# A change to a kernel

A Trainium2 kernel in Tile. Each change is traced through the code before it is run; then its result is given, and at the end why.

## The inputs

From the reference program:

~~~python
D_MODEL = 1024
BATCH = 1
SEQ = 256
DEPTH = 2
F32 = jnp.float32
GRID_W = 64
CTX_LEN = 256
EPS = 1e-6
LRU_WIDTH = D_MODEL // 2
LRU_BLOCKS = 8
LRU_BLOCK = LRU_WIDTH // LRU_BLOCKS
LRU_C = 8.0
CONV_W = 4
CONV_PAD = (2, 1)
GLA_HEADS = 4
GLA_DK = 64
GLA_DV = 128
GLA_KEY = GLA_HEADS * GLA_DK
GLA_VAL = GLA_HEADS * GLA_DV
GLA_RANK = 16
GLA_TAU = 16.0
GLA_CHUNK = 64
MIX_WIDTH = LRU_WIDTH + GLA_VAL
EVEN_SPLITS = (LRU_WIDTH, LRU_WIDTH, GLA_KEY, GLA_KEY, GLA_VAL, GLA_VAL, GLA_RANK, GLA_RANK)
EVEN_IN = sum(EVEN_SPLITS)
ATT_HEADS = 8
KV_HEADS = 2
Q_PER_KV = ATT_HEADS // KV_HEADS
HEAD_DIM = 128
ROPE_THETA = 10000.0
Q_BLOCK = 128
QKV_SPLITS = (ATT_HEADS * HEAD_DIM, KV_HEADS * HEAD_DIM, KV_HEADS * HEAD_DIM)
QKV_WIDTH = sum(QKV_SPLITS)
N_GROUPS = 4
EXPERTS_PER_GROUP = 4
N_EXPERTS = N_GROUPS * EXPERTS_PER_GROUP
EXPERT_HIDDEN = 512
TOP_K = 2
kernel_name = "hybrid_rglru_gla_gqa_hmoe_dit"
~~~

The reference program's inputs, by name, type and shape:

~~~text
x: float32 [1, 256, 1024]
c: float32 [1, 1024]
ctx: float32 [1, 256, 1024]
c_ctx: float32 [1024]
norm1: float32 [2, 1024]
norm2: float32 [2, 1024]
w_ada: float32 [2, 1024, 6144]
b_ada: float32 [2, 6144]
ev_w_in: float32 [1, 1024, 2592]
ev_conv_w: float32 [1, 4, 512]
ev_conv_b: float32 [1, 512]
ev_lru_wa: float32 [1, 2, 8, 64, 64]
ev_lru_ba: float32 [1, 2, 512]
ev_lru_wi: float32 [1, 2, 8, 64, 64]
ev_lru_bi: float32 [1, 2, 512]
ev_lru_lam: float32 [1, 2, 512]
ev_gla_wg: float32 [1, 2, 16, 256]
ev_gla_bg: float32 [1, 2, 256]
ev_gla_norm: float32 [1, 128]
ev_w_out: float32 [1, 1024, 1024]
od_w_qkv: float32 [1, 1024, 1536]
od_q_norm: float32 [1, 128]
od_k_norm: float32 [1, 128]
od_w_o: float32 [1, 1024, 1024]
moe_wg: float32 [2, 1024, 4]
moe_bg: float32 [2, 4]
moe_we: float32 [2, 1024, 16]
moe_be: float32 [2, 16]
moe_w1: float32 [2, 16, 1024, 512]
moe_w3: float32 [2, 16, 1024, 512]
moe_w2: float32 [2, 16, 512, 1024]
~~~

## The kernel

This version passes the check below. Parts that the changes do not touch are left out, as marked.

~~~python
from contextlib import ExitStack
import numpy as np
import concourse.bass as bass
import concourse.tile as tile
from concourse import mybir
from concourse._compat import with_exitstack
from concourse.masks import make_identity
F32 = mybir.dt.float32
F32R = mybir.dt.float32r
BF16 = mybir.dt.bfloat16
I32 = mybir.dt.int32
AF = mybir.ActivationFunctionType
# ... lines 13 to 16 left out
P = 128
# ... lines 18 to 20 left out
EPS = 1e-6
NE = 16
NU = 12
BIG = 8
SEQ = (0, 8, 1, 2, 9, 3, 4, 10, 5, 6, 7, 11)
# ... lines 26 to 92 left out
ZY = 1
# ... lines 94 to 113 left out
        self.tc, self.engine, self.on = tc, engine, False
# ... lines 115 to 123 left out
def backbone(ctx, tc, I, out):
# ... lines 125 to 128 left out
        for e, nm in ((act, "a"), (dve, "d"), (pool, "g"), (pe, "p"), (sp, "s")):
            e.on = nm in names
    const = ctx.enter_context(tc.tile_pool(name="const", bufs=1))
    rt = ctx.enter_context(tc.tile_pool(name="rt", bufs=1))
    raw_p = ctx.enter_context(tc.tile_pool(name="raw", bufs=N_RAW))
    split_p = ctx.enter_context(tc.tile_pool(name="split", bufs=N_SPLIT))
    acc_p = ctx.enter_context(tc.tile_pool(name="acc", bufs=N_ACC, space=PSUM))
    aux_p = ctx.enter_context(tc.tile_pool(name="aux", bufs=3, space=PSUM))
    ada_p = ctx.enter_context(tc.tile_pool(name="ada", bufs=1, space=PSUM))
    dram = ctx.enter_context(tc.tile_pool(name="dram", bufs=1, space=DRAM))
    def acc():
        return acc_p.tile([P, 512], F32, tag="acc", name="acc")
# ... lines 141 to 143 left out
    slots = [(split_p, ("hi", "lo"))] * N_ADA + [(raw_p, "raw")] * N_RAW
# ... lines 145 to 181 left out
                r = Pair(*(pl.tile([P, 1024], F32R, tag=t, name="raw").bitcast(F32) for t in tag))
# ... lines 183 to 190 left out
                r = pl.tile([P, 2048], F32, tag=tag, name="raw")
# ... lines 192 to 277 left out
        where.update((key, n) for n, (key, _) in enumerate(order))
# ... lines 279 to 301 left out
    ident = const.tile([P, P], F32, name="ident")
# ... lines 303 to 313 left out
    act.activation(ce, cv, AF.Exp, scale=-1.0)
# ... lines 315 to 323 left out
    def rsqrt(dst, ssum, n, scale):
        v = const.tile([P, n], F32, tag="rs_v", name="rs_v", bufs=3)
        dve.tensor_scalar(v, ssum, scale, EPS, op0=ALU.mult, op1=ALU.add)
        rsqrt_of(dst, v, n)
    def rsqrt_of(dst, v, n):
        t = const.tile([P, n], F32, tag="rs_t", name="rs_t", bufs=3)
        pool.tensor_tensor(dst, v, half_neg[:, 0:n], op=ALU.pow)
        dve.tensor_tensor(t, dst, dst, op=ALU.mult)
        dve.scalar_tensor_tensor(t, t, -0.5, v, op0=ALU.mult, op1=ALU.mult)
        dve.scalar_tensor_tensor(dst, t, 1.5, dst, op0=ALU.add, op1=ALU.mult)
# ... lines 334 to 336 left out
            ada_ps["ps"] = ada_p.tile([P, 512], F32, tag="ada", name="ada")
        ps, b = ada_ps["ps"], 3 * l + j
# ... lines 339 to 351 left out
        for _ in range(min(n, len(ada_todo))):
# ... lines 353 to 362 left out
            ad0_ps[n] = ada_p.tile([P, 512], F32, tag="ada", name="ad0")
# ... lines 364 to 371 left out
        ps = []
# ... lines 373 to 386 left out
        ps = aux()
# ... lines 388 to 433 left out
    def split(src, on_act=True):
        hi = split_p.tile([P, 1024], F32R, tag="hi", name="whi")
        lo = split_p.tile([P, 1024], F32R, tag="lo", name="wlo")
# ... lines 437 to 454 left out
        pe.matmul(ps, a[0], b[0], start=first, stop=False)
        pe.matmul(ps, a[0], b[1], start=False, stop=False)
        pe.matmul(ps, a[1], b[0], start=False, stop=last)
# ... lines 458 to 466 left out
    def unit_cols(name, b, hT, done, tokens_still, tiles=range(4), halves=(0, 1), after=None, on_act=True,
# ... lines 468 to 470 left out
        if by_tile:
            parts = []
            for h in halves:
                raw = feed((name, b, h))
# ... lines 475 to 486 left out
        for n, h in enumerate(halves):
            raw = feed((name, b, h))
# ... lines 489 to 506 left out
    def norm_T(hp, wide):
        ss = hp.tile([P, 4], F32, name="ss1")
        rs = hp.tile([P, 4], F32, name="rs1")
# ... lines 510 to 516 left out
            jk = split_p.tile([P, D], F32R, tag="hi", name="jk")
# ... lines 518 to 527 left out
        ps, rows = aux(), tmp("rows")
# ... lines 529 to 558 left out
    def first_unit(hT, parts, done):
# ... lines 560 to 566 left out
            x, y = raws[n // 2][:, n % 2 * 1024:(n % 2 + 1) * 1024], split_p.tile([P, 1024], F32R, tag="hi", name="whi")
# ... lines 568 to 570 left out
            y = split_p.tile([P, 1024], F32R, tag="lo", name="wlo")
# ... lines 572 to 590 left out
        x, hi = weights_hi(0)
# ... lines 592 to 594 left out
        for n in range(3):
# ... lines 596 to 600 left out
            x, hi = weights_hi(n + 1)
# ... lines 602 to 670 left out
        for nm, m, c, b in (("A2", n2, 0, 3 * l + 2), ("B2", mod[l], 2, 3 * l + 1)):
# ... lines 672 to 679 left out
        ps = aux()
# ... lines 681 to 684 left out
        ps = aux()
# ... lines 686 to 696 left out
    def route(l, NT, tmp, stream, h2_of, router):
# ... lines 698 to 700 left out
        pl = ada_p.tile([P, 512], F32, tag="ada", name="pl") if l else acc()
# ... lines 702 to 776 left out
        def scale(t):
            rss[t] = rt.tile([P, 1], F32, tag=f"r2{t}", name="r2")
            rsqrt_of(rss[t], ssq[:, t0 + t, 1:2], 1)
        def tile_(t, late=False):
            i = stream(t)
            if l:
                for h in range(2):
                    sl = slice(h * 512, (h + 1) * 512)
                    x = xres[:, t0 + t, sl].rearrange("q (p k) -> q p k", k=4)
                    hi, lo = (v[:, t, sl].rearrange("q (k p) -> q p k", k=4) for v in h2_of(t))
# ... lines 787 to 814 left out
        R.tile, R.logits, R.scale, R.halves_0 = tile_, both, scale, halves_0
        R.finish = lambda early=None: route_end(R, l, NT, early)
        return R
    def route_end(R, l, NT, early=None):
# ... lines 819 to 857 left out
        def units(counts):
            cf, rank, cap = (rt.tile([P, NE], F32, tag=nm, name=nm) for nm in ("cf", "rank", "cap"))
            R.unit, R.half = (rt.tile([P, NE], F32, name=nm) for nm in ("unit", "half"))
            big = square_of(aux()[:, 0:NE * NE])
            dve.tensor_tensor(cf, counts, cfb, op=ALU.add)
            ci, cj = (cf.unsqueeze(d).to_broadcast([P, NE, NE]) for d in (2, 1))
            dve.tensor_tensor(big, cj, ci, op=ALU.is_gt)
            dve.tensor_reduce(rank, big, axis=AX.X, op=ALU.add)
            dve.tensor_scalar(cap, rank, float(BIG), None, op0=ALU.is_ge)
            dve.tensor_scalar(R.half, rank, float(BIG + 4), None, op0=ALU.is_ge)
            dve.tensor_scalar(cap, cap, -float(P // 2), float(P), op0=ALU.mult, op1=ALU.add)
            dve.scalar_tensor_tensor(R.unit, R.half, -4.0, rank, op0=ALU.mult, op1=ALU.add)
            R.rank = rank
            return cap
        def experts():
            big, of = square_of(aux()[:, 0:NE * NE]), rt.tile([P, NE], F32, tag="of", name="of")
# ... lines 874 to 902 left out
        def to_units():
# ... lines 904 to 914 left out
            small = split_p.tile([P, 1024], F32R, tag="hi", name="oh").bitcast(BF16)
# ... lines 916 to 943 left out
            def weights_of():
# ... lines 945 to 952 left out
                dve.tensor_tensor(vw_, m.unsqueeze(2).to_broadcast([P, NK, 3, NU]),
                                  part.unsqueeze(3).to_broadcast([P, NK, 3, NU]), op=ALU.mult)
# ... lines 955 to 960 left out
            slots_ = [pk[:, k * NT:(k + 1) * NT].unsqueeze(2) for k in range(2)]
            return ix, weights_of, (slots_, [m[:, k * NT:(k + 1) * NT] for k in range(2)])
        def prepare(room=None):
# ... lines 964 to 970 left out
            if l == 0:
                at = R.Mf.rearrange("p t g e -> p t (g e)")
                dve.tensor_tensor(at, pos, cap.unsqueeze(1).to_broadcast([P, NT, NE]), op=ALU.subtract)
            for k in range(2):
# ... lines 975 to 977 left out
                row = rt.tile([P, NT], F32, tag=f"dst{k}", name=f"dst{k}")
                dve.tensor_scalar(row, tid[:, 0:NT], float(k * NTK), None, op0=ALU.add)
                w_ = row, wq[k].rearrange("p t o -> p (t o)"), tid[:, 0:NT]
                for n, x in zip((1, 2, 0), w_):
                    dve.tensor_tensor(v[:, :, n, :], M[k], x.unsqueeze(2).to_broadcast([P, NT, NE]), op=ALU.mult)
                R.vals.append(v)
        def tables(base, nm):
            ps, ne = aux(), R.vals[0].shape[3]
            for n in range(2 * NT):
                t, k = n // 2, n % 2
                oh = rt.tile([P, P], F32, tag="oh", name="oh", bufs=N_OH)
                dve.tensor_scalar(oh, iota, float(base), R.pk[k][:, t, :], op0=ALU.add, op1=ALU.is_equal)
                pe.matmul(ps[:, 0:3 * ne], oh, R.vals[k][:, t].rearrange("p a e -> p (a e)"),
                          start=(n == 0), stop=(n == 2 * NT - 1))
            w = rt.tile([P, ne], F32, tag=nm + "w", name=nm + "w")
            ix = rt.tile([P, 2 * ne], I32, tag=nm + "i", name=nm + "i")
            far = rt.tile([P, 2 * ne], F32, tag=nm + "f", name=nm + "f")
# ... lines 995 to 1002 left out
    def gather(l, dst, idx):
        n = h2d[l].shape[0]
        pool.indirect_dma_start(out=dst, out_offset=None, in_=h2d[l],
# ... lines 1006 to 1011 left out
    def spare(l, wk, d4, e, jx, jw, nb=2, c2=None):
# ... lines 1013 to 1021 left out
        for hf in range(2):
            ps = aux()
            for kk in range(4):
                k = 4 * hf + kk
                pe.transpose(ps[:, kk * P:(kk + 1) * P], xg[:, k * P:(k + 1) * P], ident)
            if c2 is None:
                act.activation(xT[:, hf * 512:(hf + 1) * 512], ps, AF.Copy)
# ... lines 1029 to 1034 left out
        for m in range(4):
            ps = aux()
            for n, w in enumerate((I["w1"], I["w3"])):
# ... lines 1038 to 1049 left out
            sl = wk.tile([P, 512], F32, tag="sl", name="slv", bufs=nb)
            act.activation(sl[:, 0:P], ps[:, 0:P], AF.Silu)
            dve.tensor_tensor(he[:, m, :], sl[:, 0:P], ps[:, P:2 * P], op=ALU.mult)
        ps = aux()
        for k in range(4):
            pe.transpose(ps[:, k * P:(k + 1) * P], he[:, k, :], ident)
        hT = wk.tile([P, 512], F32, tag="sl", name="hTv", bufs=nb)
        act.activation(hT, ps, AF.Copy)
        y = d4("yv")
        for m in range(4):
            wt = d4("wv")
            src = I["w2"][l, bass.ds(e, 1)].rearrange("o (k p) n -> (o p) k n", p=P)
# ... lines 1062 to 1066 left out
            act.activation(y[:, m * 256:(m + 1) * 256], ps[:, 0:256], AF.Copy, scale=cw)
        scatter(l, ci[:, 1:2], y)
    pa = ExitStack()
    hp = pa.enter_context(tc.tile_pool(name="hp", bufs=1))
    tp = pa.enter_context(tc.tile_pool(name="tp", bufs=N_TMP0))
    wp = pa.enter_context(tc.tile_pool(name="wp", bufs=N_WIDE))
    raw2_p = ctx.enter_context(tc.tile_pool(name="raw2", bufs=N_RAW2, side="right", reuse_waits="tile"))
    def tmp(name="t"):
        return tp.tile([P, 512], F32, tag="t", name=name)
    def wide(name="w"):
        if name in IN_B.split():
            return raw2_p.tile([P, 2048], F32, tag="raw", name=name).rearrange("p (m n) -> p m n", m=4)
        return wp.tile([P, 4, 512], F32, tag="w", name=name)
    pcol = hp.tile([P, 4, 12], F32, name="pcol")
    sp.dma_start(pcol, I["pcol"])
    for t in range(4):
        src = I["ctx"] if t < 2 else I["x"]
        sp.dma_start(xres[:, t, :], src[(t % 2) * P:(t % 2 + 1) * P, :])
    hb = hp.tile([P, 4, 4], F32, name="hb")
    dve.tensor_scalar(hb, pcol[:, :, 5:9], 0.5, None, op0=ALU.mult)
# ... lines 1087 to 1089 left out
    act.activation(e_, e_, AF.Exp, scale=-1.0)
# ... lines 1091 to 1104 left out
    slots += [(raw2_p, "raw")] * N_RAW2
# ... lines 1106 to 1108 left out
    def take_xa(m, ps):
        act.activation(xa[:, m, :], ps, AF.Copy)
# ... lines 1111 to 1117 left out
    def lru(d):
        th, a, b, q = (wide(n + str(d)) for n in ("th", "a", "b", "q"))
        for m in range(4):
            blk = slice(m * P, (m + 1) * P)
# ... lines 1122 to 1124 left out
            act.activation(th[:, m, :], pr, AF.Tanh, scale=0.5, bias=hb[:, m, d:d + 1])
            act.activation(b[:, m, :], pi, AF.Tanh, scale=0.5, bias=hb[:, m, 2 + d:3 + d])
            act.activation(a[:, m, :], th[:, m, :], AF.Exp, scale=nsp4[:, m, d:d + 1], bias=nsp4[:, m, d:d + 1])
            act.activation(th[:, m, :], th[:, m, :], AF.Tanh, scale=sp4[:, m, d:d + 1], bias=sp4[:, m, d:d + 1])
# ... lines 1129 to 1131 left out
        act.activation(q, q, AF.Sqrt, scale=0.25)
        for m in range(4):
# ... lines 1134 to 1137 left out
            else:
                for s, init in ((0, 0.0), (256, h[:, 0:1])):
                    sl = slice(s, s + 256)
# ... lines 1141 to 1148 left out
    sp.dma_start(gbc, I["gbc"])
    gnb = hp.tile([P, P], F32, name="gnb")
    sp.dma_start(gnb, I["gnb"])
    msk = hp.tile([P, 2, P], I32, name="msk")
    sp.dma_start(msk, I["gmask"])
    wlr = hp.tile([P, KD, 32], F32, name="wlr")
    sp.dma_start(wlr, I["w_lr"])
    wg4 = tmp("wg4")
    sp.dma_start(wg4, I["wg4"])
    lru(0)
    z_todo = list(range(8))
    def zeros(at):
# ... lines 1161 to 1165 left out
        for _ in range(n):
            i = z_todo.pop(0)
            (act, pool)[Z_Q].dma_start(yd[0][i * P:(i + 1) * P, :].rearrange("p (c n) -> p c n", n=512),
                                       zero.unsqueeze(1).to_broadcast([P, 2, 512]))
    zeros(0)
    qk = wide("qk")
    def take_qk(m, ps):
        with tc.high_priority():
            act.activation(qk[:, m, :], ps, AF.Copy)
    pin("qk")
# ... lines 1176 to 1185 left out
    act.activation(lrp, plr, AF.Copy)
    az, mz = wide("az"), wide("mz")
    for n in range(4):
# ... lines 1189 to 1191 left out
        bias = gbc[:, d, ct:ct + 1]
        act.activation(az[:, n, :], pz, AF.Abs, bias=bias)
        dve.tensor_scalar(mz[:, n, :], pz, bias, 0.0, op0=ALU.add, op1=ALU.min)
    act.activation(az, az, AF.Exp, scale=-1.0)
    act.activation(az, az, AF.Ln, bias=1.0)
# ... lines 1197 to 1201 left out
    for n in range(4):
        r = slice(None) if n < 2 else slice(None, None, -1)
        dve.tensor_tensor(mz[:, n, :], mz[:, n, :], az[:, n, :], op=ALU.subtract)
# ... lines 1205 to 1208 left out
    for d in range(2):
        dd = slice(2 * d, 2 * d + 2)
        g4 = g[:, dd, :].rearrange("p n (c i) -> p (n c) i", i=CH)
        last = g4[:, :, CH - 1:CH] if d == 0 else g4[:, :, 0:1]
        dve.tensor_tensor(kd[:, dd, :].rearrange("p n (c i) -> p (n c) i", i=CH), g4,
                          last.to_broadcast([P, 16, CH]), op=ALU.subtract)
        act.activation(kd[:, dd, :], kd[:, dd, :], AF.Exp, scale=-1.0 / 16)
        act.activation(dec[:, dd, :], last.rearrange("p (n c) o -> p n (c o)", n=2), AF.Exp, scale=1.0 / 16)
        dve.tensor_tensor(kd[:, dd, :], kd[:, dd, :], qk[:, 2:4, :], op=ALU.mult)
        act.activation(kg[:, dd, :], g[:, dd, :], AF.Exp, scale=-1.0 / 16)
        pool.tensor_tensor(kg[:, dd, :], kg[:, dd, :], qk[:, 2:4, :], op=ALU.mult)
        act.activation(qg[:, dd, :], g[:, dd, :], AF.Exp, scale=1.0 / 16)
        dve.scalar_tensor_tensor(qg[:, dd, :], qg[:, dd, :], 0.125, qk[:, 0:2, :], op0=ALU.mult, op1=ALU.mult)
    zeros(1)
    vt = wide("v")
    def take_v(m, ps):
        with tc.high_priority():
            act.activation(vt[:, m, :], ps, AF.Copy)
# ... lines 1227 to 1230 left out
    for n in range(4):
        ps = aux()
        for t in range(4):
            pe.transpose(ps[:, t * P:(t + 1) * P], kd[:, n, t * P:(t + 1) * P], ident)
        act.activation(kdT[:, n, :], ps, AF.Copy)
    S = {}
    for d in range(2):
        seq = list(range(8)) if d == 0 else [3, 2, 1, 0, 7, 6, 5, 4]
        for ct in range(2):
            n4 = 2 * d + ct
            dsb = [aux(), aux()]
            for c in seq[:-1]:
                pr, t = c % 2, c // 2
                row = slice(pr * CH, (pr + 1) * CH)
# ... lines 1245 to 1262 left out
    def take_r(m, ps):
        th = sg[:, m, :]
        act.activation(th, ps, AF.Tanh, scale=0.5)
        dve.scalar_tensor_tensor(th, th, 1.0, ps, op0=ALU.add, op1=ALU.mult)
        th3 = th.rearrange("p (h e) -> p h e", h=4)
        dve.scalar_tensor_tensor(th3, th3, 0.5, gnb.unsqueeze(1).to_broadcast([P, 4, P]),
# ... lines 1269 to 1275 left out
    half = [slice(pr * CH, (pr + 1) * CH) for pr in range(2)]
    for tpr in range(2):
        at = {}
        for d in range(2):
            ps = [aux(), aux()]
            for ti in range(2):
                tok = slice((2 * tpr + ti) * P, (2 * tpr + ti + 1) * P)
# ... lines 1283 to 1293 left out
            for pr in range(2):
# ... lines 1295 to 1297 left out
                if not G_HALF:
                    dve.copy_predicated(av, msk[:, d:d + 1, :].to_broadcast([P, 4, P]), pv)
                else:
                    for cp, hc in enumerate(half):
                        dve.copy_predicated(av[hc, :, hc], msk[hc, d:d + 1, hc].to_broadcast([CH, 4, CH]),
# ... lines 1303 to 1305 left out
        ps = [aux(), aux()]
        for ti in range(2):
            t = 2 * tpr + ti
            for ct in range(2):
                reg = slice((2 * ti + ct) * P, (2 * ti + ct + 1) * P)
# ... lines 1311 to 1323 left out
        for pr in range(2):
            o, jk = ob[:, 2 * tpr + pr, :], tmp("jk")
            act.activation(o, ps[pr], AF.Copy)
            for ti in range(2):
                for ct in range(2):
                    reg = slice((2 * ti + ct) * P, (2 * ti + ct + 1) * P)
                    n = (2 * tpr + ti) * 4 + 2 * ct + pr
                    act.activation(jk[:, 0:P], o[:, reg], AF.Square, accum_out=oss[:, n:n + 1])
    rsqrt(ors, oss, 16, 1.0 / P)
# ... lines 1333 to 1335 left out
    for t in range(4):
        for h in range(4):
            n = 4 * t + h
            ct, pr = h // 2, h % 2
            reg = slice((2 * (t % 2) + ct) * P, (2 * (t % 2) + ct + 1) * P)
            hs_ = slice(h * P, (h + 1) * P)
            dve.scalar_tensor_tensor(yb[:, t, hs_], ob[:, 2 * (t // 2) + pr, reg], ors[:, n:n + 1],
                                     sg[:, t, hs_], op0=ALU.mult, op1=ALU.mult)
# ... lines 1344 to 1347 left out
    def take_ga(m, ps):
        x2, x3 = tmp("ga2"), tmp("ga3")
        act.activation(x2, ps, AF.Square)
        dve.tensor_scalar(x2, x2, 0.044715, 1.0, op0=ALU.mult, op1=ALU.add)
        dve.tensor_tensor(x3, x2, ps, op=ALU.mult)
        act.activation(x3, x3, AF.Tanh, scale=GELU_C)
        dve.scalar_tensor_tensor(x3, x3, 1.0, ps, op0=ALU.add, op1=ALU.mult)
        dve.scalar_tensor_tensor(ya[:, m, :], x3, 0.5, ya[:, m, :], op0=ALU.mult, op1=ALU.mult)
    unit_cols("w_in", 4, hT, take_ga, False, after=ada_in)
    for b in range(4):
        ps = aux()
        for t in range(4):
            pe.transpose(ps[:, t * P:(t + 1) * P], yb[:, t, b * P:(b + 1) * P], ident)
        act.activation(mhi[:, 4 + b, :], ps, AF.Copy)
        dve.tensor_tensor(mlo[:, 4 + b, :], ps, mhi[:, 4 + b, :].bitcast(F32), op=ALU.subtract)
    for m in range(4):
        act.activation(mhi[:, m, :], ya[:, m, :], AF.Copy)
        dve.tensor_tensor(mlo[:, m, :], ya[:, m, :], mhi[:, m, :].bitcast(F32), op=ALU.subtract)
    pin("mix")
    load_router()
    for t in range(4):
        src = I["ctx"] if t < 2 else I["x"]
# ... lines 1370 to 1384 left out
    for n in range(2):
        def add_res(t, ps, n=n):
            y = tmp("y")
            sl = slice(n * 512, (n + 1) * 512)
# ... lines 1389 to 1391 left out
            if n == 1:
                if t == LATE_T:
                    late_h2[0](1)
                R.scale(t)
# ... lines 1396 to 1409 left out
    if N_SP0:
        more_slots(split_p, N_SP0, ("hi", "lo"))
# ... lines 1412 to 1416 left out
    xh_p = ctx.enter_context(tc.tile_pool(name="xh", bufs=2, reuse_waits="tile"))
    parts_p = pm.enter_context(tc.tile_pool(name="parts", bufs=N_PARTS, reuse_waits="tile"))
# ... lines 1419 to 1423 left out
    xg01 = parts_p.tile([P, 2048], F32, tag="raw", name="xg01")
    act.activation(xg01.rearrange("p (n s) -> p n s", s=P), iota.unsqueeze(1).to_broadcast([P, 16, P]), AF.Copy, scale=0.0)
    xs, hs = {}, {}
# ... lines 1427 to 1454 left out
    def prep_x(i):
        xg = xgs.pop(i)
        two = SEQ[i] >= BIG
        xh = xh_p.tile([P, KD, P], F32 if two else F32R, tag="xh", name="xf" if two else "xh")
        xl = None if two else xh_p.tile([P, KD, P], F32R, tag="xl", name="xl")
        for hf in range(2):
            ps = aux()
            for kk in range(4):
                k = 4 * hf + kk
                pe.transpose(ps[:, kk * P:(kk + 1) * P], xg[:, k * P:(k + 1) * P], ident)
            a = xh[:, 4 * hf:4 * hf + 4, :].rearrange("p k n -> p (k n)")
            act.activation(a, ps, AF.Copy)
            if not two:
                b = xl[:, 4 * hf:4 * hf + 4, :].rearrange("p k n -> p (k n)")
                dve.tensor_tensor(b, ps, a.bitcast(F32), op=ALU.subtract)
        xs[i] = xh, xl
    def halves(ps, lhsT, raws, sl, first, last):
        for o in range(2):
            c = slice(o * (P // 2), (o + 1) * (P // 2))
# ... lines 1474 to 1491 left out
    def hidden(i, n, h):
        if h == 0:
            hs[i, n] = acc()
        xh, xl = xs[i]
        if SEQ[i] >= BIG:
            raws = [feed((n, 0, i, o, h)) for o in range(2)]
            for kk in range(4):
                k = 4 * h + kk
                halves(hs[i, n], xh[:, k, :], raws, slice(kk * 512, (kk + 1) * 512), k == 0, k == KD - 1)
            return
        for q, wh, wl in quarters(i, n, h):
            for kk in range(2):
                k = 4 * h + 2 * q + kk
                mm3(hs[i, n], (xh[:, k, :], xl[:, k, :]), [x[:, kk * 512:(kk + 1) * 512] for x in (wh, wl)],
# ... lines 1506 to 1509 left out
    def last_tokens(i):
        u = slice(SEQ[i], SEQ[i] + 1)
# ... lines 1512 to 1520 left out
    def turn_last(i):
        ps = aux()
        for t in range(4):
            pe.transpose(ps[:, t * P:(t + 1) * P], last_ow[:, (i - NU + N_LAST) * 512 + t * P:][:, 0:P], ident)
        act.activation(back[i - NU], ps, AF.Copy)
# ... lines 1526 to 1550 left out
    if CAP:
        state["cap"] = where["w_qkv", 2, 0] + CAP - 1 - KA0
    def get_parts():
        state["cap"] = len(order)
        for t in F_ORDER:
            if t < N_PARTS:
                pt = parts_p.tile([P, 2048], F32, tag="raw", name="pt")
                parts[t] = fetch_moe(0, {"ya": pt[:, 0:D], "yb": pt[:, D:2 * D]}.get, t, 4)
            else:
                parts[t] = fetch_moe(0, d4, t, 4)
    def merge(t):
        ya, yb = parts[t]
        dve.tensor_tensor(ya, ya, yb, op=ALU.add)
        for n in range(2):
            sl = slice(n * 512, (n + 1) * 512)
# ... lines 1566 to 1569 left out
    state["lo"] = dve
    for e in range(NU):
        two = SEQ[e] >= BIG
# ... lines 1573 to 1577 left out
        sl = wk.tile([P, 512], F32, tag="sl", name="sl")
        act.activation(sl, hs[e, 0], AF.Silu)
# ... lines 1580 to 1582 left out
        with high_if(HE):
            dve.tensor_tensor(he.rearrange("q k p -> q p k"), sl.rearrange("q (p k) -> q p k", k=4),
                              hs[e, 1].rearrange("q (p k) -> q p k", k=4), op=ALU.mult)
        if e + 1 < NU:
            hidden(e + 1, 0, 0)
        ps = aux()
        for k in range(4):
            pe.transpose(ps[:, k * P:(k + 1) * P], he[:, k, :], ident)
        hh = wk.tile([P, 512], F32 if two else F32R, tag="hh", name="hf" if two else "hh")
        if not two:
            hl = wk.tile([P, 512], F32R, tag="hl", name="hl")
        with high_if(HE):
            act.activation(hh, ps, AF.Copy)
            if not two:
                dve.tensor_tensor(hl, ps, hh.bitcast(F32), op=ALU.subtract)
# ... lines 1598 to 1602 left out
        py = [acc(), acc()]
        for h in range(2):
            if two:
                raws = [feed((2, 0, e, o, h)) for o in range(2)]
                for n in range(2):
                    for kk in range(2):
                        k = 2 * h + kk
                        halves(py[n], hh[:, k * P:(k + 1) * P], raws,
                               slice(kk * D + n * 512, kk * D + (n + 1) * 512), k == 0, k == 3)
            else:
                for q, wh, wl in quarters(e, 2, h):
                    k = 2 * h + q
                    ks = slice(k * P, (k + 1) * P)
                    for n in range(2):
                        ws = slice(n * 512, (n + 1) * 512)
# ... lines 1618 to 1632 left out
        if e >= NU - N_LAST:
            yh, yl = last_y[e] = [wk.tile([P, D], F32R, tag="d4", name="yl", bufs=N_D4) for _ in range(2)]
            for n in range(2):
                sl = slice(n * 512, (n + 1) * 512)
                act.activation(yh[:, sl], py[n], AF.Copy, scale=wgt[:, SEQ[e]:SEQ[e] + 1])
                dve.scalar_tensor_tensor(yl[:, sl], py[n], wgt[:, SEQ[e]:SEQ[e] + 1], yh[:, sl].bitcast(F32),
                                         op0=ALU.mult, op1=ALU.subtract)
        else:
            y = d4("y")
            for n in range(2):
                act.activation(y[:, n * 512:(n + 1) * 512], py[n], AF.Copy, scale=wgt[:, SEQ[e]:SEQ[e] + 1])
            scatter(0, ix[:, NU + SEQ[e]:NU + SEQ[e] + 1], y)
    def finish_moe(t):
        for n in range(2):
            sl = slice(n * 512, (n + 1) * 512)
# ... lines 1648 to 1655 left out
            square(t, n, wk.tile([P, 512], F32, tag=("sl", "he")[n], name="jk"))
    A1, B1 = A1B1
    hs1 = [{}, {}]
    def norm1(s, tiles, xn_of, v_of):
        xn = {}
        for t in tiles:
            rs = rt.tile([P, 1], F32, tag=f"r1{t}", name="r1")
            rsqrt_of(rs, ssq[:, t, 1:2], 1)
            xn[t] = xn_of(t)
            if s in XN_ACT:
                act.activation(xn[t], xres[:, t, :], AF.Copy, scale=rs)
            elif s in XN_POOL:
                pool.tensor_scalar(xn[t], xres[:, t, :], rs, None, op0=ALU.mult)
            else:
                dve.tensor_scalar(xn[t], xres[:, t, :], rs, None, op0=ALU.mult)
        for k2 in range(0, KD, 2):
            ps = aux()
            for k in (k2, k2 + 1):
                for n, t in enumerate(tiles):
                    c = 256 * (k - k2) + n * P
                    pe.transpose(ps[:, c:c + P], xn[t][:, k * P:(k + 1) * P], ident)
            for k in (k2, k2 + 1):
                v = v_of()
                if s in N1_ACT:
                    act.activation(v, ps[:, 256 * (k - k2):256 * (k - k2) + 256], AF.Identity,
                                   scale=A1[:, k, s:s + 1], bias=B1[:, k, s:s + 1])
# ... lines 1682 to 1684 left out
                for n, t in enumerate(tiles):
                    hi, lo = (x[t][:, k, :] for x in hs1)
                    act.activation(hi, v[:, n * P:(n + 1) * P], AF.Copy)
                    (pool if (s, k % 2) in LO_POOL else dve).tensor_tensor(
                        lo, v[:, n * P:(n + 1) * P], hi.bitcast(F32), op=ALU.subtract)
    hi_ = ExitStack()
    if FIN_HIGH:
        hi_.enter_context(tc.high_priority())
    pin("fin")
    finish_moe(0)
    finish_moe(1)
    ada_go(KA0)
    if GATE:
        state["one"] = wk.tile([P, 512], F32, tag=("sl", "he")[GATE - 1], name="one")[:, 0:1]
        act.activation(state["one"], ones, AF.Copy)
    for t in range(2):
        for n in range(2):
            hs1[n][t] = xh_p.tile([P, KD, P], F32R, tag=("xh", "xl")[n], name="h1")
    norm1(1, (0, 1), lambda t: parts[t][0], lambda: wk.tile([P, 256], F32, tag="v", name="v", bufs=N_V))
    if FIN_HIGH == 1:
        hi_.close()
    finish_moe(2)
    finish_moe(3)
    hi_.close()
    ada_go(KA)
    pm.close()
    pb = ExitStack()
# ... lines 1712 to 1721 stand in the diff
        for t in (2, 3):
            hs1[n][t] = h[:, :, (t - 2) * P:(t - 1) * P]
    raw4_p = ctx.enter_context(tc.tile_pool(name="raw4", bufs=N_RAW4, side="right", reuse_waits="tile"))
    pin("n10")
    norm1(0, (2, 3), lambda t: xp.tile([P, D], F32, tag="xn", name="xn"),
          lambda: xp.tile([P, 256], F32, tag="v", name="v"))
    class Tokens:
        def __init__(self, tiles):
            self.tiles = tiles
# ... lines 1731 to 1736 stand in the diff
    p2 = ExitStack()
# ... lines 1738 to 1769 stand in the diff
        return [pl.tile(shape, F32R, name=name + x) for x in "hl"]
    def put(dst, src, at=lambda x: x):
        hi = at(dst[0])
        act.activation(hi, src, AF.Copy)
        if len(dst) == 2:
            dve.tensor_tensor(at(dst[1]), src, hi.bitcast(F32), op=ALU.subtract)
    def mm(ps, a, b, first=True, last=True):
        if len(a) == 2:
            mm3(ps, a, b, first, last)
        else:
            pe.matmul(ps, a[0], b[0], start=first, stop=last)
    kT = parts_of(hp2, [P, 2, 512], "kT", S3)
# ... lines 1782 to 1793 stand in the diff
            more_slots(xh_p, 2, ("xh", "xl"))
        if R4_AT == n:
            more_slots(raw4_p, N_RAW4)
    slots_at(0)
    state["high"] = HIGH_KV
    state["lo"] = (dve, pool)[KV_POOL]
    pin("kv")
    los[:] = LO_KV
    unit_cols("w_qkv", 2, hT, take_kv, True, by_tile=True)
    state["high"] = True
    state["lo"] = dve
# ... lines 1805 to 1813 stand in the diff
                    pe.transpose(pt[:, h * P:(h + 1) * P], z[:, h * P:(h + 1) * P], ident)
                qT[b, t] = parts_of(hp2, [P, 512], f"qT{b}{t}", S3)
                put(qT[b, t], pt)
            pending.append(turn)
        return f
    pin("q")
# ... lines 1820 to 1825 stand in the diff
    ada_go(Q1)
    flush()
    los[:] = LO_W
    pin("att")
# ... lines 1830 to 1836 stand in the diff
        mm(ps, [x[:, (h % 4) * P:(h % 4 + 1) * P] for x in qT[h // 4, t]], [x[:, h // 4, :] for x in kT])
# ... lines 1838 to 1846 stand in the diff
        g, p = h // 4, prob.pop((h, t))
        pt = aux()
        for k in range(4):
            pe.transpose(pt[:, k * P:(k + 1) * P], p[:, k * P:(k + 1) * P], ident)
        if t == 2:
            pT[h] = [[tp1.tile([P, 512], F32R, tag="t", name="pT") if V3 else tmp1("pT") for _ in range(1 + V3)]
                     for _ in range(2)]
        for k in range(2):
            put(pT[h][k], pt[:, k * 256:(k + 1) * 256].rearrange("p (k n) -> p k n", k=2),
                lambda x: x.rearrange("p (k n) -> p k n", k=2)[:, :, (t - 2) * P:(t - 1) * P])
        if t == 3:
            def out_():
                po = acc()
                q = pT.pop(h)
                for k in range(4):
                    mm(po[:, 0:256], [x[:, k, g * P:(g + 1) * P] for x in vv],
                       [x[:, (k % 2) * 256:(k % 2 + 1) * 256] for x in q[k // 2]], k == 0, k == 3)
                act.activation(ohi[:, h, :], po[:, 0:256], AF.Copy)
                dve.tensor_tensor(olo[:, h, :], po[:, 0:256], ohi[:, h, :].bitcast(F32), op=ALU.subtract)
            pending.append(out_)
    items = [(h, t) for h in range(8) for t in (2, 3)]
    for n in range(ATT_LAG):
        scores(*items[n])
    for n, it in enumerate(items):
        if n + ATT_LAG < len(items):
# ... lines 1872 to 1876 left out
        if left > 8 >= len(ada_todo) or n == 0 and left <= 8:
            g1 = rows(tmp1, 0, 4, mod[1], 0)
        if left and not ada_todo:
            n2 = scale2(tmp1, 1)
# ... lines 1881 to 1886 left out
    h2s = [h2_p.tile([P, 2, D], F32R, name="h2" + n) for n in ("hi", "lo")]
# ... lines 1888 to 1892 left out
    tmp3 = tmp1
    pin("wo")
    for n in range(2):
        if n == 0:
            R = route(1, 2, tmp3, lambda t: 0, lambda t: h2s, router)
        def add_res1(t, ps, n=n):
# ... lines 1899 to 1903 left out
            if n == 1:
                R.scale(t)
# ... lines 1906 to 1917 left out
    def one_hots(q):
        oh, es = h2_p.tile([P, 2, 4, HC], F32R, tag="oh", name="oh", bufs=1), slice(4 * q, 4 * q + 4)
        for t in range(2):
            dve.scalar_tensor_tensor(oh[:, t], iota[:, 0:HC].unsqueeze(1).to_broadcast([P, 4, HC]), 1.0,
                                     pm_[:, t, es].unsqueeze(2).to_broadcast([P, 4, HC]), op0=ALU.add, op1=ALU.is_equal)
# ... lines 1923 to 1930 left out
    more_slots(split_p, N_SPLIT, ("hi", "lo"))
# ... lines 1932 to 1937 left out
    for k in range(2):
        dst = wt if k == 0 else tw
        dve.tensor_tensor(dst, R.M[k], R.wq[k].to_broadcast([P, 2, NE]), op=ALU.mult)
# ... lines 1941 to 1946 left out
    def gather_quad(q, k2, bank):
# ... lines 1948 to 1952 left out
        oh, ps = OH[q], bank()
# ... lines 1954 to 1958 left out
        for n, k in enumerate((k2, k2 + 1)):
            v, (A2, B2) = ps[:, n * 256:(n + 1) * 256], (c2[m][:, k, :] for m in ("A2", "B2"))
            act.activation(x[k // 4][:, k % 4, :], v, AF.Identity, scale=A2, bias=B2)
        for o in range(2):
            xT[2 * q + o] = [x[k // 4][:, k % 4, o * P:(o + 1) * P] for k in range(KD)]
    def back_pair(p):
        ps, es = ada_p.tile([P, 512], F32, tag="ada", name="cT"), slice(2 * p, 2 * p + 2)
        ohs = [OH[p // 2][:, t, 2 * (p % 2):2 * (p % 2) + 2, :].bitcast(F32).rearrange("p e s -> p (e s)")
               for t in range(2)]
        for t in range(2):
            pe.transpose(ps[:, t * P:(t + 1) * P], ohs[t], ident)
# ... lines 1970 to 1972 left out
        act.activation(ct_, ps[:, 0:256], AF.Copy)
# ... lines 1974 to 1978 left out
        return ada_p.tile([P, 512], F32, tag="ada", name="gat")
# ... lines 1980 to 2017 left out
    def half_of(p, n, h, between=None):
# ... lines 2019 to 2021 left out
        for kk in range(4):
            k = 4 * h + kk
            both(hs2[p, n], p, xT[p][k], raws, slice(kk * 512, (kk + 1) * 512), k == 0, k == KD - 1)
# ... lines 2025 to 2030 left out
    for p in range(NE // 2):
# ... lines 2032 to 2039 left out
        sl, he = (wk.tile([P, 512], F32, tag="y", name=nm, bufs=4) for nm in ("sl", "he"))
# ... lines 2041 to 2048 left out
        def turn_he():
            ps = ada_p.tile([P, 512], F32, tag="ada", name="heT")
            for k in range(4):
                pe.transpose(ps[:, k * P:(k + 1) * P], he[:, k, :], ident)
            act.activation(sl, ps, AF.Copy)
# ... lines 2054 to 2059 left out
        py = [aux(), aux()]
        for h in range(2):
            raws = [feed((2, 1, 2 * p + o, h)) for o in range(2)]
            for i in range(4):
                n, kk = (i % 2, i // 2) if p >= NE // 2 - KKM else (i // 2, i % 2)
                k = 2 * h + kk
                both(py[n], p, sl[:, k * P:(k + 1) * P], raws,
                     slice(kk * D + n * 512, kk * D + (n + 1) * 512), k == 0, k == 3)
            more(4 + 2 * h)
        ys = []
        for n in range(2):
            yh, yl = (wk.tile([P, 512], F32R, tag="y", name=nm, bufs=4) for nm in ("yh", "yl"))
            dve.scalar_tensor_tensor(py[n], py[n], ws, g2[n], op0=ALU.mult, op1=ALU.mult)
            act.activation(yh, py[n], AF.Copy)
            dve.tensor_tensor(yl, py[n], yh.bitcast(F32), op=ALU.subtract)
# ... lines 2075 to 2084 left out
    for n in range(2):
        for t in range(2):
            sl = slice(n * 512, (n + 1) * 512)
# ... lines 2088 to 2090 left out
    pm.close()
_OUT_SHAPE = (1, 256, 1024)
def _layout(i):
    f = {}
    f["x"] = i["x"].reshape(256, D)
    f["ctx"] = i["ctx"].reshape(256, D)
    f["cvec"] = np.stack([i["c"].reshape(P, KD), i["c_ctx"].reshape(P, KD)], axis=-1)
    f["w_ada"] = i["w_ada"]
    f["b1c"] = i["b_ada"][0, 0:2 * D].reshape(2, KD, P).transpose(2, 0, 1)
    f["n1c"] = i["norm1"].reshape(2, KD, P).transpose(2, 0, 1)
    n2 = np.zeros((2, P, 512), np.float32)
    ba = np.zeros((2, P, 512), np.float32)
    for c in range(4):
        for s in range(2):
            for l in range(2):
                if c < 2:
                    n2[l, 32 * c + 2 * (3 * l + 2) + s] = i["norm2"][l, c * 512:(c + 1) * 512]
                for j in range(3):
                    ba[l, 32 * c + 2 * (3 * l + j) + s] = i["b_ada"].reshape(2, 3, 4, 512)[l, j, c]
    f["n2rows"] = n2
    f["bada"] = ba
    def units(w, cols):
        w = w.reshape(KD, P, -1).transpose(1, 0, 2)
        return np.stack([w[:, :, c:c + 512].reshape(P, KD * 512) for c in cols])
    w = i["ev_w_in"][0]
# ... lines 2116 to 2129 stand in the diff
        pc[:, :, n] = r.reshape(4, P).T
    f["pcol"] = pc
    f["gbc"] = i["ev_gla_bg"][0].reshape(2, 2, P).transpose(2, 0, 1)
    wg = np.zeros((P, 2, 256), np.float32)
    for c in range(4):
        for d in range(2):
            wg[32 * c + 16 * d:32 * c + 16 * d + 16, d] = i["ev_gla_wg"][0, d]
    f["wg4"] = wg.reshape(P, 512)
    f["gnb"] = np.broadcast_to(i["ev_gla_norm"][0], (P, P))
    bd = np.zeros((2, 2, P, 4, P), np.float32)
    for g, nm in enumerate(("ev_lru_wa", "ev_lru_wi")):
        for n in range(8):
            r = 64 * (n % 2)
            bd[g, :, r:r + 64, n // 2, r:r + 64] = i[nm][0, :, n]
    f["bd"] = bd.reshape(2, 2, P, 512).transpose(2, 1, 0, 3).reshape(P, 4, 512)
    j, q = np.arange(P)[:, None], np.arange(P)[None, :]
    same = j // CH == q // CH
    f["gmask"] = np.stack([same & (j <= q), same & (j >= q)], axis=1).astype(np.int32)
    rw = np.zeros((2, P, KD, 20), np.float32)
    for nm, cs in (("moe_wg", slice(0, 4)), ("moe_we", slice(4, 20))):
        rw[0, :, :, cs] = i[nm][0].reshape(KD, P, -1).transpose(1, 0, 2)
        rw[1, :, :, cs] = i[nm][1].reshape(2, P, 4, -1).transpose(1, 0, 2, 3).reshape(P, KD, -1)
    f["rw"] = rw.transpose(1, 0, 2, 3)
    rb = np.concatenate([i["moe_bg"], i["moe_be"]], axis=1)
    f["rb"] = np.broadcast_to(rb[None], (P, 2, 20))
    q = np.arange(4)
    f["upm"] = np.broadcast_to((q[None, :] >= q[:, None]).astype(np.int32), (P, 4, 4))
    f["iota"] = np.broadcast_to(np.arange(P).astype(np.float32), (P, P))
    f["tid"] = (np.arange(P)[:, None] + P * np.arange(4)[None] + 1).astype(np.float32)
    rows = np.stack([np.concatenate([f["tid"], f["tid"]], 1), np.concatenate([f["tid"], f["tid"] + NTOK], 1)], -1)
    f["rows4"] = np.concatenate([rows // 32 * 32, rows % 32], -1).astype(np.float32)
    for n in ("w1", "w3", "w2"):
        f[n] = i["moe_" + n]
    return {k: np.ascontiguousarray(v) for k, v in f.items()}
def kernel(**inputs):
    import concourse.bacc as bacc
    from concourse.bass_utils import run_bass_kernel_spmd
    feeds = _layout({k: np.asarray(v) for k, v in inputs.items()})
# ... lines 2168 to 2175 left out
~~~

## The check

Each version is built for the chip and then run in the instruction-level simulator with its race detector on. The run must end, and the outputs must be finite and agree with the reference within bounds. A version can fail by a data race, a semaphore race, a deadlock, NaN or inf, wrong values, a read of memory that it has not written, or a refusal by the build. The simulator fills memory that was never written with NaN and refuses most reads of bytes that still belong to an earlier tile. Tile gives a tile its slot at its first write; tiles of one tag take their slots in the order in which the code first writes them, while other ready work may be reordered; a deadlock over slots is found when the kernel is built.

## Change 1, to the kernel above

~~~diff
--- before.py
+++ after.py
@@ -1712,10 +1712,12 @@
     hp1 = pb.enter_context(tc.tile_pool(name="hp1", bufs=1, reuse_waits="tile"))
     px = ExitStack()
     xp = px.enter_context(tc.tile_pool(name="xn", bufs=4, reuse_waits="tile"))
-    rope = hp1.tile([P, 2, 2, 64], F32, name="rope")
+    qkc = hp1.tile([P, 2], F32, name="qkc")
+    act.dma_start(qkc, I["qkc"])
+    rope, qkn = (xp.tile([P, 2, 2, P], F32, name=n, bufs=1) for n in ("rope", "qkn"))
     act.dma_start(rope, I["rope"])
-    qkn = hp1.tile([P, 2, P], F32, name="qkn")
     act.dma_start(qkn, I["qkn"])
+    turns = [hp1.tile([P, 2, 2, P], F32, name="turns") for _ in range(2)]
     raw3_p = ctx.enter_context(tc.tile_pool(name="raw3", bufs=2, side="right", reuse_waits="tile"))
     for n in range(2):
         h = raw3_p.tile([P, KD, 256], F32R, tag="raw", name="h1")
@@ -1731,6 +1733,8 @@
         def __getitem__(self, key):
             _, k, t = key
             return self.tiles[t.start // P][:, k, :]
+    for w in range(2):
+        dve.tensor_tensor(turns[w], rope, qkn[:, w].unsqueeze(2).to_broadcast([P, 2, 2, P]), op=ALU.mult)
     hT = [Tokens(x) for x in hs1]
     px.close()
     tp1 = pb.enter_context(tc.tile_pool(name="tp1", bufs=N_TMP1, reuse_waits="tile"))
@@ -1738,32 +1742,20 @@
     hp2 = p2.enter_context(tc.tile_pool(name="hp2", bufs=1, reuse_waits="tile"))
     def tmp1(name="t"):
         return tp1.tile([P, 512], F32, tag="t", name=name)
-    def heads(raw, w, n, t):
-        hs_ = hp1.tile([P, n], F32, tag="hs", name="hs", bufs=4)
-        rs = hp1.tile([P, n], F32, tag="hr", name="hr", bufs=4)
+    def squares(raw, n, ss):
         y = tmp1("hy")
         for h in range(n):
-            act.activation(y[:, h * P:(h + 1) * P], raw[:, h * P:(h + 1) * P], AF.Square, accum_out=hs_[:, h:h + 1])
-        rsqrt(rs, hs_, n, 1.0 / P)
-        for h in range(n):
-            sl = slice(h * P, (h + 1) * P)
-            dve.scalar_tensor_tensor(y[:, sl].rearrange("p (two j) -> p j two", two=2),
-                                     raw[:, sl].rearrange("p (j two) -> p j two", two=2), rs[:, h:h + 1],
-                                     qkn[:, w, :].rearrange("p (j two) -> p j two", two=2),
-                                     op0=ALU.mult, op1=ALU.mult)
-        if t < 2:
-            return y
-        z, a, b = (y, tmp1("ha"), tmp1("hb")) if ZY else (tmp1("hz"), tmp1("ha"), tmp1("hb"))
-        y4, z4, a4, b4 = (x[:, 0:n * P].rearrange("p (h two j) -> p h two j", h=n, two=2) for x in (y, z, a, b))
-        co, si = (rope[:, t - 2, k:k + 1, :].to_broadcast([P, n, 64]) for k in range(2))
-        x1, x2 = y4[:, :, 0, :], y4[:, :, 1, :]
-        dve.tensor_tensor(a4[:, :, 0, :], x1, co, op=ALU.mult)
-        dve.tensor_tensor(a4[:, :, 1, :], x1, si, op=ALU.mult)
-        pool.tensor_tensor(b4[:, :, 0, :], x2, si, op=ALU.mult)
-        pool.tensor_tensor(b4[:, :, 1, :], x2, co, op=ALU.mult)
-        dve.tensor_tensor(z4[:, :, 0, :], a4[:, :, 0, :], b4[:, :, 0, :], op=ALU.subtract)
-        dve.tensor_tensor(z4[:, :, 1, :], a4[:, :, 1, :], b4[:, :, 1, :], op=ALU.add)
-        return z
+            act.activation(y[:, h * P:(h + 1) * P], raw[:, h * P:(h + 1) * P], AF.Square, accum_out=ss[:, h:h + 1])
+        return y
+    def turned_by(raw, w, n, t, a):
+        b = tmp1("hb")
+        x, a4, b4 = (v[:, 0:n * P].rearrange("p (h two j) -> p h two j", h=n, two=2) for v in (raw, a, b))
+        co, si = (turns[w][:, k, t - 2].rearrange("p (two j) -> p two j", two=2).unsqueeze(1)
+                  .to_broadcast([P, n, 2, 64]) for k in range(2))
+        dve.tensor_tensor(a4, x, co, op=ALU.mult)
+        dve.tensor_tensor(b4, x[:, :, ::-1, :], si, op=ALU.mult)
+        dve.tensor_tensor(a[:, 0:n * P], a[:, 0:n * P], b[:, 0:n * P], op=ALU.add)
+        return a
     def parts_of(pl, shape, name, three):
         if not three:
             return [pl.tile(shape, F32, name=name)]
@@ -1782,12 +1774,24 @@
     vv = parts_of(hp2, [P, 4, 256], "vv", V3)
     def take_kv(t, ps):
         put(vv, ps[:, 256:512], lambda x: x[:, t, :])
-        z = heads(ps[:, 0:256], 1, 2, t)
+        hs_, rs = (hp1.tile([P, 2], F32, tag=nm, name=nm, bufs=4) for nm in ("hs", "hr"))
+        y = squares(ps, 2, hs_)
+        rsqrt(rs, hs_, 2, 1.0 / P)
+        z = turned_by(ps, 1, 2, t, tmp1("ha")) if t >= 2 else ps
+        for g in range(2):
+            sl = slice(g * P, (g + 1) * P)
+            act.activation(y[:, sl], z[:, sl], AF.Copy, scale=rs[:, g:g + 1])
         def turn():
             pt = aux()
             for g in range(2):
-                pe.transpose(pt[:, g * P:(g + 1) * P], z[:, g * P:(g + 1) * P], ident)
-            put(kT, pt[:, 0:256].rearrange("p (g n) -> p g n", g=2), lambda x: x[:, :, t * P:(t + 1) * P])
+                pe.transpose(pt[:, g * P:(g + 1) * P], y[:, g * P:(g + 1) * P], ident)
+            hi, lo = (x[:, :, t * P:(t + 1) * P] for x in kT)
+            pt = pt[:, 0:256].rearrange("p (g n) -> p g n", g=2)
+            if t >= 2:
+                put(kT, pt, lambda x: x[:, :, t * P:(t + 1) * P])
+            else:
+                act.activation(hi, pt, AF.Copy, scale=qkc[:, 1:2])
+                dve.scalar_tensor_tensor(lo, pt, qkc[:, 1:2], hi.bitcast(F32), op0=ALU.mult, op1=ALU.subtract)
         pending.append(turn)
     def slots_at(n):
         if XH_AT == n:
@@ -1805,9 +1809,15 @@
     state["one"] = None
     slots_at(1)
     qT = {}
+    qs, qr = (hp1.tile([P, 2, 2, 4], F32, name=nm) for nm in ("qs", "qr"))
+    def norms_q(b):
+        ss, dst = (x[:, b].rearrange("p t h -> p (t h)") for x in (qs, qr))
+        v = const.tile([P, 8], F32, tag="rs_v", name="rs_v", bufs=3)
+        dve.tensor_scalar(v, ss, P * EPS, None, op0=ALU.add)
+        rsqrt_of(dst, v, 8)
     def take_q(b):
         def f(t, ps):
-            z = heads(ps, 0, 4, t)
+            z = turned_by(ps, 0, 4, t, squares(ps, 4, qs[:, b, t - 2]))
             def turn():
                 pt = aux()
                 for h in range(4):
@@ -1820,6 +1830,7 @@
     los[:] = LO_Q
     for b in range(2):
         unit_cols("w_qkv", b, hT, take_q(b), True, (2, 3), by_tile=True)
+        norms_q(b)
         ada_go(KQ)
         if b == 0:
             slots_at(2)
@@ -1830,7 +1841,6 @@
     slots_at(3)
     ohi = raw3_p.tile([P, KD, 256], F32R, tag="raw", name="ohi")
     olo = raw3_p.tile([P, KD, 256], F32R, tag="raw", name="olo")
-    SC = float(P) ** -0.5
     prob, pT = {}, {}
     def scores(h, t):
         ps = acc()
@@ -1838,9 +1848,10 @@
         mx = hp1.tile([P, 1], F32, tag="mx", name="mx", bufs=4)
         sm = hp1.tile([P, 1], F32, tag="sm", name="sm", bufs=4)
         dve.tensor_reduce(mx, ps, axis=AX.X, op=ALU.max)
-        dve.tensor_scalar(mx, mx, -SC, None, op0=ALU.mult)
+        sc = qr[:, h // 4, t - 2, h % 4:h % 4 + 1]
+        dve.scalar_tensor_tensor(mx, mx, -1.0, sc, op0=ALU.mult, op1=ALU.mult)
         p = prob[h, t] = tmp1("p")
-        act.activation(p, ps, AF.Exp, scale=SC, bias=mx, accum_out=sm)
+        act.activation(p, ps, AF.Exp, scale=sc, bias=mx, accum_out=sm)
         dve.reciprocal(sm, sm)
         dve.tensor_scalar(p, p, sm, None, op0=ALU.mult)
     def values(h, t):
@@ -2116,14 +2127,19 @@
     f["w_in"] = units(w, (0, 1024, 1536, 2048, 512))
     f["w_lr"] = w.reshape(KD, P, -1).transpose(1, 0, 2)[:, :, 2560:2592]
     f["w_out"] = units(i["ev_w_out"][0], (0, 512))
-    f["w_qkv"] = units(i["od_w_qkv"][0], (0, 512, 1024))
+    apart = np.concatenate([np.arange(0, P, 2), np.arange(1, P, 2)])
+    cols = np.arange(1536)
+    cols[:1280] = (np.arange(0, 1280, P)[:, None] + apart[None]).reshape(-1)
+    f["w_qkv"] = units(i["od_w_qkv"][0][:, cols], (0, 512, 1024))
     f["w_o"] = units(i["od_w_o"][0], (0, 512))
     fr = np.float32(10000.0) ** (-np.arange(32, dtype=np.float32) / np.float32(32))
     tt = np.arange(256)
     ang = np.concatenate([(tt // 64).astype(np.float32)[:, None] * fr, (tt % 64).astype(np.float32)[:, None] * fr], 1)
-    f["rope"] = np.stack([np.cos(ang), np.sin(ang)], 1).astype(np.float32).reshape(2, P, 2, 64).transpose(1, 0, 2, 3)
-    qk = np.concatenate([i["od_q_norm"], i["od_k_norm"]])
-    f["qkn"] = np.broadcast_to(qk[None], (P, 2, P))
+    co, si = (g(ang).astype(np.float32).reshape(2, P, 64) for g in (np.cos, np.sin))
+    f["rope"] = np.stack([np.concatenate([co, co], 2), np.concatenate([-si, si], 2)]).transpose(2, 0, 1, 3)
+    qk = np.concatenate([i["od_q_norm"], i["od_k_norm"]])[:, apart]
+    f["qkn"] = np.broadcast_to(np.stack([qk, np.roll(qk, 64, 1)], 1)[None], (P, 2, 2, P))
+    f["qkc"] = qk.T
     pc = np.zeros((P, 4, 12), np.float32)
     rows = [*i["ev_conv_w"][0], i["ev_conv_b"][0], *i["ev_lru_ba"][0], *i["ev_lru_bi"][0], *i["ev_lru_lam"][0]]
     for n, r in enumerate(rows):
~~~

### Trace

1. The hunks in order.
- H1: adds `qkc` [P,2] in `hp1`; moves `rope` and `qkn` to `xp` as [P,2,2,P], bufs=1; adds `turns`, two tiles [P,2,2,P] in `hp1`, both `name="turns"`.
- H2: two VectorE products write `turns[0]` and `turns[1]` before `px.close()`.
- H3: `heads` becomes `squares` and `turned_by`, using `tp1` tag "t" and reading PSUM `raw` and `turns[w]`.
- H4: `take_kv` uses tags "hs" and "hr", a ScalarE Copy with `scale=rs`, and scales context keys by `qkc` after the transpose.
- H5: adds `qs`, `qr` [P,2,2,4], and `norms_q` with tag "rs_v"; `take_q` calls the new helpers.
- H6: `norms_q(b)` after each `unit_cols`.
- H7: removes `SC`.
- H8: `scores` takes a column of `qr` as scale.
- H9: permutes the host columns of `w_qkv`, and builds new `rope`, `qkn`, `qkc`.

2. H1, slots of `turns`. The pool is `tc.tile_pool(name="hp1", bufs=1, reuse_waits="tile")`. The call is `hp1.tile([P, 2, 2, P], F32, name="turns") for _ in range(2)`, with no `tag` and no `bufs`. The tag defaults to the name, so both tiles carry tag "turns", and that tag has one slot of 2·2·128·4 = 2048 bytes per partition. By contrast, `qs, qr` use `name=nm` and `qT` uses `f"qT{b}{t}"`, so those get separate tags.

3. H2, first writes. The loop is `for w in range(2): dve.tensor_tensor(turns[w], ...)`. Trip w=0 takes the one slot. Trip w=1 is the first write of `turns[1]`, which needs the slot, so it waits for the release of `turns[0]`. That release depends on every reader of `turns[0]`.

4. Who reads each tile? `turns[0]` is read in `turned_by(ps, 0, 4, t, ...)` from `take_q`, for b = 0, 1 and t = 2, 3, in two products each. `turns[1]` is read in `turned_by(ps, 1, 2, t, tmp1("ha"))` from `take_kv`, for t = 2, 3. The code issues kv before q. Ready work may be reordered, so the question is whether all q readers can finish before any kv reader starts. Their data inputs, `hT`, the q weights and `turns[0]`, do not come from `kT`. The answer depends on tag order.

5. Tag "t" in `tp1`. First writes follow code order:
- kv t=0: hy. kv t=1: hy.
- kv t=2: hy, ha, hb. kv t=3: hy, ha, hb.
- q b=0, t=2: hy, hb, and likewise through b=1, t=3.

The order of kv tiles comes from left-out lines (default `tiles=range(4)`), but the whole kv unit precedes q. The first write of kv `ha` at t=2 is `dve.tensor_tensor(a4, x, co, op=ALU.mult)`, and `co` is a view of `turns[1]`. The q tile `hy` is first written by the Square in `squares`, later in the same tag, so it comes after that write. The q readers of `turns[0]` write `a4`, which is that `hy`, and `b4`, which is a still later `hb`.

6. The cycle.
- The write of `turns[1]` waits for the release of `turns[0]`.
- That release waits for the q products reading `turns[0]`.
- Those products write q's `hy` and `hb`, which are first written only after kv's `ha`.
- Kv's `ha` is first written by a product that reads `turns[1]`.

The value of `N_TMP1` does not enter, because the constraint is order within the tag and not the slot count. No schedule breaks the cycle. It is a deadlock over slots, and it is found at build.

7. Could a refusal come earlier, for space? Per partition, `hp1` loses `rope` (1024 bytes) and `qkn` (1024 bytes). It gains `turns` (2048), `qkc` (8) and `qs`/`qr` (64 each) before padding. `xp` gains 2 × 2048 bytes until `px.close()`. The other pool sizes are left out, so the total cannot be formed.

8. Operands of the new instructions.
- H2: `qkn[:, w]` is [P,2,P] and broadcasts to [P,2,2,P], matching `rope` in the order (k, t, j). Both inputs start at partition 0.
- `turned_by`: each product has one PSUM tensor input, `x`, plus SBUF `co` or `si`. The Trainium skill, "PSUM — Partial Sum Buffer", allows a VectorE instruction at most one tensor input from PSUM, and that holds here.
- `x[:, :, ::-1, :]` steps −64 elements inside one partition row, with three free dims.
- The two GpSimd products on `b4` are gone, so GpSimd does not touch the PSUM `raw`.
- `scalar_tensor_tensor(lo, pt, qkc[:, 1:2], hi.bitcast(F32), ...)` has one PSUM input and an SBUF pointer scalar.
- `hi, lo = (... for x in kT)` needs two parts, which means `S3` true. Its value is left out.

9. Rotation values. After `apart`, the first 64 columns of a head are x1 and the last 64 are x2. For k=0, `turns` = [co·g1, co·g2]. For k=1, `rope` is [−si, si] and the rolled norm is [g2, g1], giving [−si·g2, si·g1]. The swapped input is [x2, x1], so the sum is [x1·g1·co − x2·g2·si, x2·g2·co + x1·g1·si]. This equals the removed formula. `cols[:1280]` covers 8 q heads and 2 k heads, and columns 1280 to 1535 of v stay in place.

10. Key norm. For t=0, `z` is `ps`, and `y` gets `ps·rs` per head over the squares that were scratch. After the transpose the partitions are features, so `qkc[:, 1:2]`, the permuted k norm, applies along the right axis. For t=3, the norm is inside `turns[1]` and `rs` is applied by the Copy. Both cases write columns 0 to 255 of `y` before the transposes read them.

11. Query scale. The old scale was rsqrt(ss/P + EPS)·P^−0.5, which equals rsqrt(ss + P·EPS). That is what `v = ss + P * EPS` produces. In `scores`, `ps` has query tokens on partitions, and `qr[:, h // 4, t - 2, h % 4]` for h=0, t=2 gives [0,0,0], for h=5, t=3 gives [1,1,1], and for h=7, t=3 gives [1,1,3]. The scale is positive, so the maximum and the bias −mx·sc stay consistent. `qs[:, b]` gets all 8 entries from `accum_out` inside `unit_cols`, provided that `done` is called before the return, as its use for both tiles implies; those lines are left out. The width 8 fits `half_neg`, since `rsqrt(ors, oss, 16, ...)` already slices 16 columns.

12. Removed waits. The q path no longer waits on `rsqrt` before the rotation. ScalarE Squares and VectorE products read the same `ps` bank, and Tile serializes same-bank accesses from two engines. The write to `a4` follows the Squares as a write-after-write on `hy`.

13. Weighing. The arithmetic and the operands check out on the printed lines. The one certain fault is the cycle of step 6, which comes from two live tiles sharing the single "turns" slot. It holds on every schedule and appears at build, before any simulation. A space refusal or a one-part `kT` is only possible, and it rests on unseen lines. The forecast is a deadlock.

Verdict before the run: it deadlocks (chance of passing: 7 in 100).

### Result

The version deadlocked.

~~~text
DeadlockException: Deadlock detected!
Tile turns_5713 (needed by I-5807, InstTensorTensor from kernel.py::118) is waiting for a slot of tag 'turns' (without tag= or offset=, a tile's tag is its name) of pool 'hp1' (bufs=1); all of that tag's slots are held by turns_5712.
Tile acc_6021 (needed by I-6043, InstMatmult from kernel.py::118) is waiting for a slot of tag 'acc' (without tag= or offset=, a tile's tag is its name) of pool 'acc' (bufs=4); all of that tag's slots are held by acc_5818, acc_5819, acc_5820, acc_5821.
Tile whi_6140 (needed by I-6142, InstActivation from kernel.py::118) is waiting for a slot of tag 'hi' of pool 'split' (bufs=4); all of that tag's slots are held by whi_6025, whi_6029, whi_6035, whi_6039.
Tile pl_6786 (needed by I-6871, InstMemset from kernel.py::118) is waiting for a slot of tag 'ada' of pool 'ada' (bufs=1); all of that tag's slots are held by ada_6418.
Tile raw_6600 (needed by I-6601, InstDMACopy from kernel.py::118) is waiting for a slot of tag 'raw' (without tag= or offset=, a tile's tag is its name) of pool 'raw2' (bufs=3); all of that tag's slots are held by raw_5688, raw_6419, raw_6453.
Tile raw_6784 (needed by I-6785, InstDMACopy from kernel.py::118) is waiting for a slot of tag 'raw' (without tag= or offset=, a tile's tag is its name) of pool 'raw' (bufs=4); all of that tag's slots are held by raw_5690, raw_6386, raw_6478, raw_6512.
Tile raw_7673 (needed by I-7675, InstDMACopy from kernel.py::118) is waiting for a slot of tag 'xh' of pool 'xh' (bufs=2); all of that tag's slots are held by raw_6537, raw_6573.
Tile raw_7674 (needed by I-7676, InstDMACopy from kernel.py::118) is waiting for a slot of tag 'xl' of pool 'xh' (bufs=2); all of that tag's slots are held by raw_6538, raw_6574.
Tile raw_7705 (needed by I-7706, InstDMACopy from kernel.py::118) is waiting for a slot of tag 'raw' (without tag= or offset=, a tile's tag is its name) of pool 'raw4' (bufs=1); all of that tag's slots are held by raw_6634.
[cut]
~~~

## Trying a fix

Steps 2 to 6 found this fault. The message's first line is that cycle: turns_5713, wanted by the InstTensorTensor I-5807, is the second tile, and turns_5712, the first, holds the only slot of tag 'turns' in 'hp1' (bufs=1). Each table needs a slot of its own.

~~~diff
--- before.py
+++ after.py
@@ -1718,5 +1718,5 @@
     act.dma_start(rope, I["rope"])
     act.dma_start(qkn, I["qkn"])
-    turns = [hp1.tile([P, 2, 2, P], F32, name="turns") for _ in range(2)]
+    turns = [hp1.tile([P, 2, 2, P], F32, name=f"turns{w}") for w in range(2)]
     raw3_p = ctx.enter_context(tc.tile_pool(name="raw3", bufs=2, side="right", reuse_waits="tile"))
     for n in range(2):
~~~

Names turns0 and turns1 give two tags with one slot each, so the second product no longer waits for the query readers. The pool grows by 2048 bytes per partition, to 4096 for both tables, against 2048 freed from rope and qkn. A space refusal is the main new risk, since the other pool sizes are left out. A fault in values or in another tag, hidden until now by the build stop, is the smaller one. Chance of passing: 77 in 100.

The patched version was refused by the build.

~~~text
ValueError: Not enough space for pool "hp2" with 28 kb per partition, max_allocated=0 in MemoryType.SB. There was 27.8125 kb per partition left
  Pool allocated at kernel.py:1742
  line 2189, in kernel: backbone(tc, aps, out)
~~~

### A second try, on top of the first

The first try's cause stands: the deadlock is gone, and the space question that step 7 left open now shows. The message gives 28 kb wanted by "hp2" and 27.8125 kb left, so 192 bytes per partition are missing. That hp1 stays open under hp2: 4096 bytes of tables replaced the 2048 of rope and qkn, so the first patch's second table cost 2048, and qkc, qs and qr add a little. The key table is read only in take_kv and the query table only after it, so one slot serves both if the query table is first written after the key unit. Its inputs lie in xp, closed by then, so they have to be loaded again into two tiles of tag "t" in tp1. Trimming small bufs would leave almost no room; this frees 2048.

~~~diff
--- before.py
+++ after.py
@@ -1718,5 +1718,8 @@
     act.dma_start(rope, I["rope"])
     act.dma_start(qkn, I["qkn"])
-    turns = [hp1.tile([P, 2, 2, P], F32, name=f"turns{w}") for w in range(2)]
+    turns = {}
+    def table(w, rope, qkn):
+        turns[w] = hp1.tile([P, 2, 2, P], F32, tag="turns", name="turns")
+        dve.tensor_tensor(turns[w], rope, qkn[:, w].unsqueeze(2).to_broadcast([P, 2, 2, P]), op=ALU.mult)
     raw3_p = ctx.enter_context(tc.tile_pool(name="raw3", bufs=2, side="right", reuse_waits="tile"))
     for n in range(2):
@@ -1734,6 +1737,5 @@
             _, k, t = key
             return self.tiles[t.start // P][:, k, :]
-    for w in range(2):
-        dve.tensor_tensor(turns[w], rope, qkn[:, w].unsqueeze(2).to_broadcast([P, 2, 2, P]), op=ALU.mult)
+    table(1, rope, qkn)
     hT = [Tokens(x) for x in hs1]
     px.close()
@@ -1805,4 +1807,8 @@
     los[:] = LO_KV
     unit_cols("w_qkv", 2, hT, take_kv, True, by_tile=True)
+    rope, qkn = (tp1.tile([P, 2, 2, P], F32, tag="t", name=n) for n in ("rope", "qkn"))
+    act.dma_start(rope, I["rope"])
+    act.dma_start(qkn, I["qkn"])
+    table(0, rope, qkn)
     state["high"] = True
     state["lo"] = dve
~~~

One table slot returns 2048 bytes against the 192 missing. The key table's readers all precede the query table's write in the code and in tag "t", so the old cycle cannot form. The reloaded tiles fit the 2048-byte slots of tp1 and need two at once, no more than the three that a key tile takes. Risks are a pending key turn holding slots, since N_TMP1 and the flush lines are left out, a later pool that is too large, and a hidden fault in values. Chance of passing: 77 in 100.

The patched version passed the check.

The run confirms that the patched version passes the check; it was not run on a chip. It cures the fault: the key table's readers no longer depend on work behind the query table. The first try's "Each table needs a slot of its own" is false, since one slot serves both in this order. Given up is the two tables' shared lifetime; the cost is two more loads and two turns of tag "t". No run tested the reload with separate slots.

## Why change 1 failed

The deciding rule is in the message: without `tag=` or `offset=`, a tile's tag is its name, and in a pool with `bufs=1` that tag has one slot when the call passes no `bufs`. A second tile of the tag is then safe only if no reader of the first depends on it. Before the change, `rope` and `qkn` stood in the same pool, each alone under its own name, so neither waited for a slot.

The second fault has another rule: the tags' slots add up in a pool that stays open, and what they take is missing from the pools opened after it. Two table slots in `hp1` left too little for `hp2`, which is opened several pools later. One slot fits, and is free of the cycle when the key table is written first and the query table after the last key product in the code.

On a chip. The build stops while the instructions are being ordered, so no program exists and nothing reaches a chip.

The trace in hindsight. Steps 2 to 6 decided the first fault, and they hold. The message names no wait on tag "t" in its printed part; it shows a wait on tag "acc", likely a second link that step 4 did not list. Step 7 left the space total open. With one table slot no space refusal came before the deadlock; with two slots the refusal came, so the cure by names alone was not enough. Steps 5, 8 and 11 also rested on left-out lines. The patched version keeps the rotation and scale arithmetic, so the simulator agrees with steps 9 to 11, and the two-part unpack of `kT` went through.

To carry over. When a change allocates several tiles in a loop or comprehension under one constant `tag`, or one constant `name` without a `tag`, count how many must be live at once against `bufs`. If a reader of the first tile comes after the second tile's first write in code order, trace the data and the shared tags for a cycle. Before adding a slot, count its bytes against the pools opened later; writing the tiles in the order of their readers may let one slot serve.
